# A change to a kernel

A Trainium2 kernel in Tile for eight cores. Each change is traced through the code before it is run; then its result is given, and at the end why.

## The inputs

From the reference program:

~~~python
D_MODEL = 2048
BATCH = 1
SEQ = 256
DEPTH = 2
N_MIXERS = 2
PLE_DIM = 256
D_FF = ((8 * D_MODEL // 3 + 255) // 256) * 256
EPS = 1e-6
GM_WIDTH = D_MODEL
GM_CHUNK = 128
GM_HEAD_DIM = 128
GM_HEADS = GM_WIDTH // GM_HEAD_DIM
S5_WIDTH = D_MODEL
S5_GROUP = 16
S5_GROUPS = S5_WIDTH // S5_GROUP
S5_STATE = 64
DT_MIN = 1e-3
DT_MAX = 1e-1
N_A = (DEPTH + 1) // 2
N_B = DEPTH // 2
kernel_name = "hybrid_gmlp_s5_interleaved_trunk"
~~~

## The kernel

This version passes the check below. Parts that the changes do not touch are left out, as marked.

~~~python
import math
import concourse.bass as bass
import concourse.tile as tile
from concourse import mybir
BF = mybir.dt.bfloat16
F32 = mybir.dt.float32
HF = mybir.dt.float16
AF = mybir.ActivationFunctionType
OP = mybir.AluOpType
AX = mybir.AxisListType
C8 = ("core_a", "core_b", "hbm")
D = 2048
FF = 704
# ... lines 14 to 46 left out
class K:
# ... lines 48 to 52 left out
    def wload(self, out, in_, free=False):
# ... lines 54 to 63 left out
        if prev is not None and not free:
# ... lines 65 to 67 left out
                mybir.DependencyInfo(mybir.DependencyClass.Sync, mybir.DependencyReason.DATA),
                reason="weight pacing")
        self.wd.append((d, n))
        return d
    def mm(self, ps, pairs, start=True, stop=True):
        n = len(pairs)
        for i, (l, r) in enumerate(pairs):
            self.nc.tensor.matmul(ps, l, r, start=start and i == 0, stop=stop and i == n - 1)
    def ts(self, out, in0, s1, op0, s2=None, op1=None, eng=None, **kw):
        e = eng or self.nc.vector
        if op1 is None:
            e.tensor_scalar(out=out, in0=in0, scalar1=s1, scalar2=None, op0=op0, **kw)
        else:
            e.tensor_scalar(out=out, in0=in0, scalar1=s1, scalar2=s2, op0=op0, op1=op1, **kw)
    def tt(self, out, a, b, op, eng=None):
        (eng or self.nc.vector).tensor_tensor(out=out, in0=a, in1=b, op=op)
    def stt(self, out, a, s, b, op0, op1, **kw):
        self.nc.vector.scalar_tensor_tensor(out=out, in0=a, scalar=s, in1=b, op0=op0, op1=op1, **kw)
    def act(self, out, in_, f, scale=1.0, **kw):
        self.nc.scalar.activation(out=out, in_=in_, func=f, scale=scale, **kw)
def bc(ap, shape):
    return ap.to_broadcast(list(shape))
_V = lambda d, e=0.0: ([("V", d)], [], e)
PREP = (
    [([("A", 1.5)], ["vc", "st1"], 0.0), ([("V", 0.4), ("A", 0.2)], [], 0.0), _V(0.5, 0.2), ([("V", 0.5), ("A", 1.6)], [], 0.0),
     _V(0.35, 1.6), _V(0.8), ([("V", 1.0), ("A", 2.0)], [], 0.0), _V(0.6, 0.6), _V(0.7), _V(1.0), _V(0.9), _V(0.9),
     ([("A", 1.3)], [], 0.0)]
    + [([("V", 0.6)], ["br1", "bxz"], 1.3), _V(0.65), _V(0.65), _V(0.65), _V(0.6), _V(0.65), _V(0.65), _V(0.65)]
    + [([("V", 0.2), ("A", 0.8)], ["cr", "xcz"], 0.0), ([("P", 0.5), ("A", 0.5)], [], 0.0), ([("A", 0.3), ("V", 0.2)], [], 0.0)]
    + 2 * [_V(0.6), _V(0.65), _V(0.65), _V(0.65)]
# ... lines 98 to 125 stand in the diff
        self.by, self.after = {}, {}
    def add(self, label, fn, ops=(), after=(), at=0.0, prio=0):
        assert label not in self.by, label
        self.by[label], self.after[label] = fn, [x for x, _ in after]
    def load(self, label, fn, dur, nbytes, after=(), free=False):
        self.add(label, fn, after=[(x, 0) for x in after])
    def order(self):
        seen, out = set(), []
        for label in ORDER:
            if label[0] == "~":
                out.append((label, lambda n=int(label[1:]): self.fill(n)))
                continue
            assert all(x in seen for x in self.after[label]), label
            seen.add(label)
            out.append((label, self.by[label]))
        assert len(seen) == len(self.by)
        return out
def bc(ap, shape):
    return ap.to_broadcast(list(shape))
def kernel(tc, ins, outs):
    k = K(tc, ins, outs[0])
    PS = bass.MemoryType.PSUM
    with tc.tile_pool(name="cst", bufs=1) as cst, tc.tile_pool(name="wts", bufs=1) as wts, \
         tc.tile_pool(name="act", bufs=1) as actp, tc.tile_pool(name="tmp", bufs=2) as tmp, \
         tc.tile_pool(name="s5t", bufs=1) as s5p, \
         tc.tile_pool(name="pf", bufs=6, space=PS) as pf, \
         tc.tile_pool(name="psm", bufs=2, space=PS) as psm, \
         tc.manual_schedule():
        build(k, cst, wts, actp, tmp, s5p, pf, psm)
def build(k, cst, wts, actp, tmp, s5p, pf, psm):
    tc, nc, ins, out = k.tc, k.nc, k.ins, k.out
    V, A, G, T, S = nc.vector, nc.scalar, nc.gpsimd, nc.tensor, nc.sync
# ... lines 158 to 162 left out
    w8t = lambda name: wts.tile([128, 16, 256], BF, name=name, tag="w8", bufs=4)
    xin = [s5p.tile([128, D], BF, name=f"xin{h}", tag=f"big{h}") for h in range(2)]
    VRa = cst.tile([16, 128], BF, name="VRa")
    VRb = cst.tile([14, 128], BF, name="VRb")
    VRc = cst.tile([40, 128], BF, name="VRc")
    LDr = cst.tile([40, 2], BF, name="LDr")
    oneb = cst.tile([128, 128], BF, name="oneb")
    V.memset(oneb[:], 1.0)
    V.memset(VRc[:], 0.0)
    idf = cst.tile([128, 128], F32, name="idf")
    G.memset(idf[:], 1.0)
    G.affine_select(out=idf[:], in_=idf[:], pattern=[[-1, 128]], compare_op=OP.is_equal, fill=0.0,
                    base=0, channel_multiplier=1)
    idb = cst.tile([128, 128], BF, name="idb")
    V.tensor_copy(out=idb[:], in_=idf[:])
    idh = cst.tile([128, 128], HF, name="idh")
    V.tensor_copy(out=idh[:], in_=idf[:])
    A.dma_start(out=VRa[:], in_=nm[0].rearrange("(r c) -> r c", c=128))
    k.wload(xin[0][:], X[0:128, :], free=True)
    warm = cst.tile([128, 1], F32, name="warm")
    k.act(warm[:], oneb[:, 0:1], AF.Gelu_apprx_tanh)
    pid = nc.sync.partition_id()
    own = lambda n=256, base=0: bass.ds(pid * n + base, n)
    A.dma_start(out=VRb[10:12, :], in_=t16(ins["gm_ln_g"][:]))
    A.dma_start(out=VRb[12:14, :], in_=t16(ins["gm_ln_b"][:]))
    A.dma_start(out=VRb[2:6, :], in_=t16(ins["norm_ffn"][:]))
    A.dma_start(out=VRb[6:10, :], in_=t16(ins["norm_ple"][:]))
    wsr = tmp.tile([128, 2, 128], BF, name="wsr", tag="k1", bufs=7)
    bsb = tmp.tile([128, 2, 128], BF, name="bsb", tag="k1", bufs=7)
    xown = tmp.tile([128, 2, 256], BF, name="xown", tag="k1", bufs=7)
    Braw = s5p.tile([128, 2, 8, 16], BF, name="Braw")
    Craw = s5p.tile([128, 2, 2, 64], BF, name="Craw")
    praw = cst.tile([128, 2, 2, 256], BF, name="praw", tag="praw")
    wpj = wts.tile([128, 2, 2, 256], BF, name="wpj")
    gfb = cst.tile([128, 256], BF, name="gfb")
    G.dma_start(out=VRc[0:2, :], in_=t16(ins["s5_d"][:]))
    G.dma_start(out=VRc[16:24, :], in_=ins["s5_a_re"][0].rearrange("(r g) p -> r (g p)", g=2))
    G.dma_start(out=VRc[24:32, :], in_=ins["s5_a_im"][0].rearrange("(r g) p -> r (g p)", g=2))
# ... lines 201 to 216 stand in the diff
            if q == 0 and o == 0:
                W13[l].append(wts.tile([128, 4, 2 * FF], BF, name=f"w13_{l}{c}", tag=f"w13_{c}"))
            return W13[l][c][:, 2 * q:2 * q + 2, o:o + n], src[:, 4 * c + 2 * q:4 * c + 2 * q + 2, 0:n]
        for q in range(2):
            ld(f"w13_{l}{c}{q}a", lambda q=q: piece(q, 0, v1, FF), after if q == 0 else (), nbytes=360448)
            ld(f"w13_{l}{c}{q}b", lambda q=q: piece(q, 768, v3, 640), nbytes=327680)
# ... lines 223 to 234 stand in the diff
                box[key] = w8t(name)
            return box[key]
        return get
    def fill(n):
        ps = psm.tile([128, 128], F32, name="fill", tag="sm")
        for _ in range(n):
            T.matmul(ps[:], oneb[:], oneb[:], start=True, stop=True)
    P.fill = fill
    gwin = kp(ins["gm_w_in"][0])
    s5b = {}
    ld8("gmv", lambda i: gmv, gwin, own(256, D), free=True)
    ld("xin1", lambda: (xin[1][:], X[128:256, :]), free=True, nbytes=524288)
    ld("vrb", lambda: (VRb[0:2, :], nm[1][own()].rearrange("(r c) -> r c", c=128)), dur=0.01)
    ld("wsr", lambda: (wsr[:], ins["gm_w_s"][0].rearrange("h t s -> t h s")), dur=0.36)
    ld("bsb", lambda: (bsb[:], ins["gm_b_s"][0].partition_broadcast(128)), dur=0.2)
    ld8("gmu", lambda i: gmu, gwin, own(256, 0))
    ld("xown", lambda: (xown[:], X.rearrange("(h p) c -> p h c", p=128)[:, :, own()]), dur=0.4)
    ld8("gmo", lambda i: gmo, kp(ins["gm_w_out"][0]))
    for c in range(3):
        ld_w13(0, c)
    ld("br0", lambda: (Braw[:, 0], ins["s5_b_re"][0].rearrange("(r g) p c -> (g p) r c", g=2)), dur=0.45)
    ld("br1", lambda: (Braw[:, 1], ins["s5_b_im"][0].rearrange("(r g) p c -> (g p) r c", g=2)), dur=0.45)
    ld("cr0", lambda: (Craw[:, 0], ins["s5_c_re"][0].rearrange("(m g) c p -> (g c) m p", m=2)), dur=0.18)
    ld("cr", lambda: (Craw[:, 1], ins["s5_c_im"][0].rearrange("(m g) c p -> (g c) m p", m=2)), dur=0.18)
    ld_w13(0, 3)
    ld_w2(0)
    ld("praw", lambda: (praw[:], ins["p"][:].rearrange("l o (h t) c -> t (l o) h c", t=128)), nbytes=262144)
    ld("wpj", lambda: (wpj[:], ins["ple_w_proj"][:].rearrange("l (t p) c -> p l t c", p=128)), nbytes=262144)
    ld("gfb", lambda: (gfb[:], ins["norm_final"][0:256].partition_broadcast(128)), dur=0.2)
    ld8("ple0", late8(PLE, 0, "ple0"), kp(ins["ple_w_gate"][0]))
    ld8("s5i", late8(s5b, 0, "s5i"), kp(ins["s5_w_in"][0]), after=["v1"])
    ld8("s5o1", late8(s5o, 1, "s5o1"), kp(ins["s5_w_out"][0]), own(256, D), after=["u1"])
    ld8("s5o0", late8(s5o, 0, "s5o0"), kp(ins["s5_w_out"][0]), own(256, 0), after=["go12"])
    for c in range(4):
        ld_w13(1, c, after=[f"f00c{c}2", f"f01c{c}2"] if c < 3 else ["f0020", "f0120"])
    ld_w2(1, after=["w2_003", "w2_013"])
    ld8("ple1", late8(PLE, 1, "ple1"), kp(ins["ple_w_gate"][1]), after=["pl02", "pl12"])
# ... lines 272 to 282 left out
    def prep_vt():
        ps = psm.tile([128, 16], BF, name=f"p_{k.lbl}", tag="sm")
        T.transpose(ps[:], VRa[:], idb[0:16, 0:16])
        V.tensor_copy(out=VT[:], in_=ps[:])
    def prep_vb():
        ps = psm.tile([128, 14], BF, name=f"p_{k.lbl}", tag="sm")
        T.transpose(ps[:], VRb[:], idb[0:14, 0:14])
# ... lines 290 to 293 left out
    def prep_vc():
        V.tensor_copy(out=VRc[32:40, :].rearrange("r (g p) -> r g p", g=2),
                      in_=bc(LDr[32:40, :].unsqueeze(2), [8, 2, 64]))
        ps = psm.tile([128, 40], BF, name=f"p_{k.lbl}", tag="sm")
        T.transpose(ps[:], VRc[:], idb[0:40, 0:40])
        V.tensor_copy(out=VC[:], in_=ps[:])
    AGT = [[actp.tile([128, 8 * 258], HF, name=f"agb{h}{i}") for i in range(2)] for h in range(2)]
    AGB = [[t[:, 0:2048].rearrange("p (j r t) -> p j r t", r=8, j=2) for t in u] for u in AGT]
    FIN = [u[1][:].bitcast(BF).rearrange("p (r c) -> p r c", r=8) for u in AGT]
# ... lines 303 to 306 left out
    with tc.collective(replica_groups=GROUPS, shared_outs=shared, sems=nsem) as cc:
# ... lines 308 to 312 left out
        R = {}
# ... lines 314 to 318 left out
        vt, ut = [None, None], [None, None]
        WcT = cst.tile([128, 2, 128], BF, name="WcT")
        Tb = cst.tile([128, 2, 128], F32, name="Tb")
        pT = cst.tile([128, 2, 2, 256], BF, name="pT")
# ... lines 323 to 333 left out
        def trans(h, b):
            ps = pf.tile([128, 8, 128], BF, name=f"p_{k.lbl}", tag="f")
            for i in range(8):
                T.transpose(ps[:, i, :], xin[h][:, (8 * b + i) * 128:(8 * b + i + 1) * 128], idb[:])
# ... lines 338 to 342 left out
        def stat0(h):
            ss = tmp.tile([128, 1], F32, name="ss")
            k.act(AGT[h][1][:, 0:D].bitcast(BF), xin[h][:], AF.Square, accum_out=ss[:])
            R["ss", h] = ss
        def stat0_b(h):
            ss = R["ss", h]
            k.ts(ss[:], ss[:], 1.0 / D, OP.mult, EPS, OP.add)
            rr = tmp.tile([128, 1], F32, name="rr0")
            k.tt(rr[:], ss[:], mhalf[:], OP.pow, eng=G)
            r0[h] = rr
        def bcast(rr, h):
            ps = psm.tile([128, 128], F32, name=f"p_{k.lbl}", tag="sm")
            T.matmul(ps[:], bc(rr[:], [128, 128]), idf[:], start=True, stop=True)
# ... lines 356 to 360 left out
        def res0(h):
            ps = psm.tile([128, 2, 128], BF, name=f"p_{k.lbl}", tag="sm")
            for j in range(2):
                T.transpose(ps[:, j, :], xown[:, h, 128 * j:128 * j + 128], idb[:])
# ... lines 365 to 371 left out
        def gm_v(h):
            ps = pf.tile([128, 256], F32, name=f"p_{k.lbl}", tag="f")
            k.mm(ps[:], [(hT[h][:, i, :], gmv[:, i, :]) for i in range(16)])
            R["v", h] = ps
        def gm_v_e(h):
# ... lines 377 to 383 left out
            k.ts(pay[:], st[:], 1.0 / D, OP.mult)
            vt[h] = v_
# ... lines 386 to 389 left out
        def gm_u(h):
            ps = pf.tile([128, 2, 128], F32, name=f"p_{k.lbl}", tag="f")
            for j in range(2):
                k.mm(ps[:, j, :], [(gmu[:, i, 128 * j:128 * j + 128], hT[h][:, i, :]) for i in range(16)])
# ... lines 394 to 400 left out
        def prep_ws():
            bss = f1("bss")
            k.ts(bss[:], bsb[:], S_UV, OP.mult)
            ps = psm.tile([128, 2, 128], BF, name=f"p_{k.lbl}", tag="sm")
            for j in range(2):
                T.transpose(ps[:, j, :], wsr[:, j, :], idb[:])
            V.tensor_copy(out=WcT[:], in_=ps[:])
            G.affine_select(out=WcT[:], in_=WcT[:], pattern=[[0, 2], [1, 128]], compare_op=OP.is_ge,
                            fill=0.0, base=0, channel_multiplier=-1)
            return bss
        def prep_ws2(bss):
            ps2 = psm.tile([128, 2, 128], F32, name=f"p_{k.lbl}", tag="sm")
            T.matmul(ps2[:], oneb[:], WcT[:], start=True, stop=True)
# ... lines 414 to 416 left out
        def gm_ln(h):
# ... lines 418 to 423 left out
            rs = tmp.tile([128, 1], F32, name="rs")
            k.tt(rs[:], va[:], mhalf[:], OP.pow, eng=G)
            R["ln", h] = ms, rs
        def gm_ln_b(h):
            ms, rs = R["ln", h]
            vn = tmp.tile([128, 256], HF, name="vn")
            k.ts(vn[:], vt[h][:], ms[:, 0:1], OP.subtract, rs[:], OP.mult)
            vn_[h] = vn
        def gm_mix(h):
            vn = vn_[h]
            ps = psm.tile([128, 2, 128], F32, name=f"p_{k.lbl}", tag="sm")
            for j in range(2):
                T.matmul(ps[:, j, :], vn[:, 128 * j:128 * j + 128], WcT[:, j, :], start=True, stop=True)
# ... lines 437 to 445 left out
        def sq_res(h):
            XSQ[h] = tmp.tile([128, 2, 128], BF, name="xsq")
# ... lines 448 to 452 left out
        def send_stats_x(h, si):
            ps = R["st", h]
            pay = actp.tile([128, 1], F32, name=f"stp{h}{si}")
            k.ts(pay[:], ps[:], S_X[si] ** 2 / D, OP.mult, EPS / 8 * S_X[si] ** 2, OP.add)
            ag(STB[h][si][:], pay[:], "R p c -> S p R c")
        RR = {}
        def recv_rr(h, si):
# ... lines 460 to 462 left out
            k.tt(rr[:], ms[:], mhalf[:], OP.pow, eng=G)
            RR[h, si] = rr
        def recv_rb(h, si):
            RB[h, si] = bcast(RR[h, si], h)
        def gm_out_e(h, j):
            ps = PS_[h]
            if j == 0:
                R["xg", h], R["go", h] = xgtile(h), ps
            k.stt(R["xg", h][:, j, :], ps[:, j, :], gu_ffn[0][:, j:j + 1], xpg[h][:, j, :], OP.mult, OP.add)
        def gm_out_r(h):
            ps = R["go", h]
            xn = acttile(h)
            k.stt(xn[:], ps[:], UP, xres[h][:], OP.mult, OP.add)
            xres[h] = xn
            sq_res(h)
            mk_xpg(h, g_ple[0])
        ffb, fps = {}, {}
        def ffn_tiles(l, b):
            if b < 2:
                return [(2 * ii + s, 768 * s + 128 * (2 * b + ii)) for ii in range(2) for s in range(2)]
            return [(0, 512), (1, 768 + 512), (2, 640)]
        def ffn_mm(l, h, b, tiles, ks, buf):
            if (l, h, b) not in fps:
                fps[l, h, b] = [pf.tile([128, 4, 128], F32, name=f"p_{k.lbl}", tag="f"), True]
            ent = fps[l, h, b]
            for slot, c in tiles:
                for kk in ks:
                    w = W13[l][kk // 4]
                    T.matmul(ent[0][:, slot, :], w[:, kk % 4, c:c + 128], kslice(buf, kk),
                             start=ent[1], stop=kk == 15, skip_group_check=True)
                    ent[1] = False
        def ffn_act(l, h, b, si):
            ps = fps[l, h, b][0]
# ... lines 496 to 502 stand in the diff
            rbb = bc(rb[:].unsqueeze(1), [128, n, 128])
            ar, br, th = f1("ar"), f1("br"), f1("th")
            k.tt(ar[:, 0:n], pv[:, 0:n, 0, :], rbb, OP.mult)
            if b == 2:
                k.tt(ar[0:64, 1], ps[0:64, 2, :], rb[0:64, :], OP.mult)
                k.stt(br[0:64, 1], ps[64:128, 2, :], S_FF, rb[64:128, :], OP.mult, OP.mult)
            regs = [(slice(0, 128), slice(0, n))] + ([(slice(0, 64), slice(1, 2))] if b == 2 else [])
            for pp, q in regs:
                k.act(th[pp, q], ar[pp, q], AF.Tanh, scale=0.5)
            k.stt(br[:, 0:n], pv[:, 0:n, 1, :], S_FF, rbb, OP.mult, OP.mult)
# ... lines 513 to 518 stand in the diff
            if b == 0:
                asrc[l, h] = actp.tile([128, 2, 8, 128], HF, name="as", tag=f"hT{h}")
# ... lines 521 to 532 stand in the diff
            ps, src = R["w2", h, b]
            dst = src[:, j, rs[0]:rs[0] + 4]
            if b % 2 == 0:
                A.copy(out=dst, in_=ps[:])
            else:
                V.tensor_copy(out=dst, in_=ps[:])
        def ffn_out_x(l, h, j, abuf):
            ag(abuf[:, j], asrc[l, h][:, j], "R p S t -> S p R t", kind="rearrange")
        T3 = {}
        def ffn_red(l, h, j, abuf):
            av = abuf[:, j]
            t1 = tmp.tile([128, 4, 128], HF, name=f"d_{k.lbl}", tag="k1", bufs=7)
            t2 = tmp.tile([128, 2, 128], HF, name="t2", tag="k1", bufs=7)
            if j == 0:
                T3[h] = (f1("t3"), xgtile(h))
            t3, xg = T3[h]
            k.tt(t1[:], av[:, 0:4], av[:, 4:8], OP.add)
            k.tt(t2[:], t1[:, 0:2], t1[:, 2:4], OP.add)
            k.tt(t3[:, j], t2[:, 0], t2[:, 1], OP.add)
            k.stt(xg[:, j, :], t3[:, j, :], gu_ple[l][:, j:j + 1], xpg[h][:, j, :], OP.mult, OP.add)
            R["xg", h] = xg
        def ffn_red_r(h, gnext):
            t3 = T3[h][0]
            xn = acttile(h)
            k.stt(xn[:], t3[:], UP, xres[h][:], OP.mult, OP.add)
            xres[h] = xn
            sq_res(h)
            if gnext is not None:
                mk_xpg(h, gnext)
        def mk_pg(h):
            R["pg", h] = pg = f1("ppg")
            for j in range(2):
                k.ts(pg[:, j, :], pp0[h][:, j, :], g_mix1[:, j:j + 1], OP.mult)
        def prep_pT(l):
            ps = psm.tile([128, 2, 256], BF, name=f"p_{k.lbl}", tag="sm")
            for kt in range(2):
                for h in range(2):
                    T.transpose(ps[:, kt, 128 * h:128 * h + 128], praw[:, l, h, 128 * kt:128 * kt + 128], idb[:])
            A.copy(out=pT[:, l], in_=ps[:])
        def prep_pp0(h):
            ps = psm.tile([128, 2, 128], F32, name=f"p_{k.lbl}", tag="sm")
            for j in range(2):
                k.mm(ps[:, j, :], [(wpj[:, 0, kt, 128 * j:128 * j + 128], pT[:, 0, kt, 128 * h:128 * h + 128])
# ... lines 576 to 579 left out
        def prep_pp1(h):
            ps = psm.tile([128, 256], F32, name=f"p_{k.lbl}", tag="sm")
            k.mm(ps[:], [(pT[:, 1, kt, 128 * h:128 * h + 128], wpj[:, 1, kt, :]) for kt in range(2)])
# ... lines 583 to 585 left out
        def ple0(h, j, si_in):
# ... lines 587 to 591 left out
            (ar, th, t1), xg, pg = R["pa", h], R["xg", h], R["pg", h]
            k.tt(ar[:, j], ps[:, j], rb[:], OP.mult)
            k.act(th[:, j], ar[:, j], AF.Tanh, scale=0.5)
# ... lines 595 to 606 left out
        def mm_feat(h, ph, w, buf):
            if ph == 0:
                PS_[h] = pf.tile([128, 2, 128], F32, name=f"p_{k.lbl}", tag="f")
            for j in ((0, 1) if ph == 0 else (ph - 1,)):
                for i in range(0 if ph == 0 else 1, 16, 2):
                    T.matmul(PS_[h][:, j, :], w[:, i, 128 * j:128 * j + 128], kslice(buf, i),
                             start=ph == 0 and j == 0 and i == 0, stop=i == 15, skip_group_check=True)
        TAB = {}
        Zt, US, PB, PY, PP = {}, {}, {}, {}, {}
        def s5_u(h, j, si):
# ... lines 617 to 622 left out
            for q in (1, 0, 2, 3):
                r = slice(32 * q, 32 * q + 32)
# ... lines 625 to 634 left out
        def s5_kl(h):
            u_ = US[h]
            psY = pf.tile([128, 2, 4, 32], F32, name=f"p_{k.lbl}", tag="f")
            first = True
            for m in range(2):
                uf = u_[:, m].rearrange("p s k -> p (s k)")
                for lag in range(4):
                    T.matmul(psY[:, m, lag:4, :].rearrange("p s k -> p (s k)"),
                             TAB["KL"][:, m, lag, :], uf[:, 0:32 * (4 - lag)], start=first, stop=False,
                             skip_group_check=True)
                    first = False
            PY[h] = psY
        def s5_scan(h, m):
            gm = slice(4 * m, 4 * m + 4)
# ... lines 649 to 681 left out
        def s5_c(h, m):
            P1, P2 = PP[h, m]
            psY, XC = PY[h], TAB["XC"]
            for s in range(4):
                for (ty, src, ri) in ((0, P1, 0), (1, P1, 1), (0, P2, 1), (1, P2, 0)):
                    for q in range(4):
                        T.matmul(psY[32 * q:32 * q + 32, m, s, :], XC[:, ty, m, s, 32 * q:32 * q + 32],
                                 src[:, ri, q, :], start=False,
                                 stop=(ri == 0 and ty == 1), skip_group_check=True,
                                 tile_position=(0, 32 * q))
# ... lines 692 to 696 left out
        def s5_gate(h):
            th, t0 = f1("sth"), f1("st0")
# ... lines 699 to 701 left out
        def s5_val(h, j):
            g = g_ffn[1]
            if j == 0:
                R["t1", h], R["xg", h] = f1("st1"), xgtile(h)
# ... lines 706 to 715 left out
        def ple1_t(h):
            ps = psm.tile([128, 256], F32, name=f"p_{k.lbl}", tag="sm")
            for j in range(2):
                T.transpose(ps[:, 128 * j:128 * j + 128], xres[h][:, j, :], idf[:])
            X5[h] = tmp.tile([128, 256], F32, name="x5t", tag="k1", bufs=7)
            A.copy(out=X5[h][:], in_=ps[:])
        def ple1(h, ph, buf):
# ... lines 723 to 726 left out
        def ple1_e(h, si):
# ... lines 728 to 737 left out
            pay = actp.tile([128, 258], BF, name=f"fpay{h}")
# ... lines 739 to 741 left out
            k.tt(pay[:, 0:256], x6[:], gfb[:], OP.mult)
            k.ts(pay[:, 256:258].bitcast(F32), ss[:], 1.0 / D, OP.mult, EPS / 8, OP.add)
# ... lines 744 to 746 left out
            ag(FIN[h].bitcast(mybir.dt.uint16), pay[:].bitcast(mybir.dt.uint16), "R p c -> S p R c")
        def final(h):
            ms = tmp.tile([128, 1], F32, name=f"d_{k.lbl}", tag="fms")
            sv_ = FIN[h][:, :, 256:258].bitcast(F32)
            V.tensor_reduce(out=ms[:], in_=sv_.rearrange("p r c -> p c r"), axis=AX.X, op=OP.add)
            rr = tmp.tile([128, 1], F32, name="frr")
            k.tt(rr[:], ms[:], mhalf[:], OP.pow, eng=G)
            o = actp.tile([128, 8, 256], BF, name="o", tag=f"hT{h}")
            for q in range(2):
                k.ts(o[:, 4 * q:4 * q + 4, :], FIN[h][:, 4 * q:4 * q + 4, 0:256], rr[:], OP.mult)
                S.dma_start(out=out[0, 128 * h:128 * h + 128, 1024 * q:1024 * q + 1024],
                            in_=o[:, 4 * q:4 * q + 4, :].rearrange("p r c -> p (r c)"))
        M = 0.0665
        BIG, HALF, SMALL = ("D", 1.46), ("D", 0.75), ("D", 0.02)
        def pe(n):
            return ("P", n * M)
        def seq(label, fn, ops, after, at=0.0, prio=-1):
            P.add(label, fn, ops, after, at, prio)
        def sends(lab, h, pieces, gbuf):
            for j in range(2):
                seq(f"{lab}{h}{j}", lambda j=j: send(h, j, gbuf), [("G", 0.1), HALF],
                    [(pieces[j], 0)] + ([(f"{lab}{h}0", 0)] if j else []))
        def mms(lab, h, key, w, gbuf, src, need):
            for ph in range(3):
                seq(f"{lab}{h}{ph}", lambda ph=ph: mm_feat(key, ph, w(), gbuf), [pe(16 if ph == 0 else 8)],
                    [(f"{src}{h}0", 0), (need, 0)] if ph == 0 else
                    [(f"{src}{h}1", 0), (f"{lab}{h}0", 0)] if ph == 1 else [(f"{lab}{h}1", 0)])
        BX = s5p.tile([128, 2, 4, 8, 2, 16], HF, name="BX", tag="big0")
        XC = s5p.tile([128, 2, 4, 8, 2, 16], HF, name="XC")
        qm, lo, io = masks(k, s5p)
# ... lines 777 to 783 stand in the diff
        seq("vt", prep_vt, [("P", 0.1), ("V", 0.1)], [], 3.75)
        seq("vb", prep_vb, [("P", 0.1), ("V", 0.6)], [("vt", 0), ("vrb", 0)])
        seq("vc", prep_vc, [("V", 0.1), ("P", 0.1), ("V", 0.1)], [("vt", 0)], 5.0)
        seq("ws1", lambda: bss.append(prep_ws()), [("V", 0.2), ("P", 0.15), ("V", 0.2), ("G", 0.3)],
            [("vt", 0), ("wsr", 0), ("bsb", 0)])
        seq("ws2", lambda: prep_ws2(bss[0]), [("P", 0.1), ("V", 0.6)], [("ws1", 0), ("vb", 0)])
        for h in range(2):
            H = lambda f, *a: (lambda: f(h_, *a))
            for b in range(2):
                seq(f"tr{h}{b}", lambda h=h, b=b: trans(h, b), [("P", 0.86 if h == 0 else 0.6)],
                    [("xin1", 0)] if h else [("vt", 0)], 0)
                seq(f"te{h}{b}", lambda h=h, b=b: trans_e(h, b), [("V", 1.12)], [(f"tr{h}{b}", 0), ("vt", 0)])
            seq(f"st{h}", lambda h=h: stat0(h), [("A", 2.0)], [("xin1", 0)] if h else [], 0 if h else 3.75)
            seq(f"sq{h}", lambda h=h: stat0_b(h), [("V", 0.1), ("G", 0.5)], [(f"st{h}", 0)])
            seq(f"v{h}", lambda h=h: gm_v(h), [("P", 2.9 if h == 0 else 2.2)], [(f"te{h}0", 0), (f"te{h}1", 0), ("gmv", 0)])
            seq(f"ve{h}", lambda h=h: gm_v_e(h), [("A", 0.85), ("V", 0.1)], [(f"v{h}", 0), (f"sq{h}", 0)])
            seq(f"lnx{h}", lambda h=h: gm_v_x(h), [("G", 0.1), SMALL], [(f"ve{h}", 0)])
            seq(f"rbi{h}", lambda h=h: rb_in(h), [("P", 0.3), ("A", 0.16)], [(f"v{h}", 0), (f"sq{h}", 0)])
            seq(f"u{h}", lambda h=h: gm_u(h), [pe(32)], [(f"te{h}0", 0), (f"te{h}1", 0), ("gmu", 0)], 0, 0)
            seq(f"ue{h}", lambda h=h: gm_u_e(h), [("V", 0.34), ("A", 0.31)], [(f"u{h}", 0), (f"rbi{h}", 0)])
            seq(f"res{h}", lambda h=h: res0(h), [("P", 0.2), ("A", 0.26), ("V", 0.4)], [("xown", 0), ("u1", 0), ("vb", 0)], 0, 1)
            seq(f"ln{h}", lambda h=h: gm_ln(h), [("V", 0.45), ("G", 0.55)], [(f"lnx{h}", 0)])
            seq(f"lnb{h}", lambda h=h: gm_ln_b(h), [("V", 0.32)], [(f"ln{h}", 0)])
            seq(f"mix{h}", lambda h=h: gm_mix(h), [("P", 0.2)], [(f"lnb{h}", 0), ("ws1", 0)])
            for j in range(2):
                seq(f"mixe{h}{j}", lambda h=h, j=j: gm_mix_e(h, j), [("V", 0.4)],
                    [(f"mix{h}", 0), ("ws2", 0), (f"ue{h}", 0)] if j == 0 else [(f"mixe{h}0", 0)])
            sends("mixx", h, (f"mixe{h}0", f"mixe{h}1"), AGB[h][0])
            mms("go", h, h, lambda: gmo, AGB[h][0], "mixx", "gmo")
            for j in range(2):
                seq(f"goe{h}{j}", lambda h=h, j=j: gm_out_e(h, j), [("V", 0.26)],
# ... lines 815 to 818 left out
            def stats(si, resd, bcst=True):
                seq(f"ss{h}{si}", lambda h=h: send_stats(h, si), [("P", 0.05)], [(resd, 0)])
                seq(f"sx{h}{si}", lambda h=h: send_stats_x(h, si), [("V", 0.07), ("G", 0.1), SMALL], [(f"ss{h}{si}", 0)])
                seq(f"rr{h}{si}", lambda h=h: recv_rr(h, si), [("V", 0.08), ("G", 0.51)], [(f"sx{h}{si}", 0)])
                if bcst:
                    seq(f"rb{h}{si}", lambda h=h: recv_rb(h, si), [("P", 0.25), ("A", 0.16)], [(f"rr{h}{si}", RBD)])
            for l in range(2):
                gin = AGB[h][1] if l == 0 else AGB[h][0]
                abuf, gbuf = (AGB[h][0], AGB[h][1]) if l == 0 else (AGB[h][1], AGB[h][0])
                si = 0 if l == 0 else 3
                stats(si, resd)
                c1 = 12 if l == 0 else 0
                last, fp = sent[1], h
                for c in range(c1 // 4):
                    for b in range(3):
                        lab = f"f{l}{h}c{c}{b}"
                        seq(lab, lambda l=l, h=h, b=b, c=c, buf=gin:
                            ffn_mm(l, h, b, ffn_tiles(l, b), range(4 * c, 4 * c + 4), buf),
                            [pe(4 * (4 if b < 2 else 3))], [(last, 0), (f"w13_{l}{c}", 0)], 0, fp)
                        last = lab
                for b in range(3):
                    tl = ffn_tiles(l, b)
                    ks = range(c1, 16)
                    groups = [(tl, ks)] if c1 else [([t], ks) for t in tl]
                    if c1 == 0 and b == 0:
                        groups = [(tl, range(0, 16, 2)), (tl, range(1, 16, 2))]
                        last = sent[0]
                    for gi, (tg, kr) in enumerate(groups):
                        lab = f"f{l}{h}{b}{gi}"
                        seq(lab, lambda l=l, h=h, b=b, tg=tg, kr=kr, buf=gin: ffn_mm(l, h, b, tg, kr, buf),
                            [pe(len(tg) * len(kr))], [(last, 0), (f"w13_{l}3", 0)] +
                            ([(sent[1], 0)] if c1 == 0 and b == 0 and gi else []), 0, fp)
                        last = lab
                    seq(f"fa{l}{h}{b}", lambda l=l, h=h, b=b, si=si: ffn_act(l, h, b, si),
# ... lines 853 to 859 stand in the diff
                    last = lab
                    if b % 2:
                        seq(f"wx{l}{h}{b // 2}", lambda l=l, h=h, b=b, abuf=abuf: ffn_out_x(l, h, b // 2, abuf),
                            [("G", 0.1), HALF], [(f"we{l}{h}{b - 1}", 0), (f"we{l}{h}{b}", 0)])
                for j in range(2):
                    seq(f"red{l}{h}{j}", lambda l=l, h=h, j=j, abuf=abuf: ffn_red(l, h, j, abuf),
                        [("V", 1.35)], [(f"wx{l}{h}{j}", 0)] + ([(f"red{l}{h}0", 0)] if j else []))
                sends(f"rex{l}", h, (f"red{l}{h}0", f"red{l}{h}1"), gbuf)
                seq(f"rer{l}{h}", lambda l=l, h=h: ffn_red_r(h, g_mix1 if l == 0 else None),
                    [("V", 0.75), ("A", 0.2)] if l == 0 else [("V", 0.35), ("A", 0.31)], [(f"red{l}{h}1", 0)])
                si += 1
                stats(si, f"rer{l}{h}", l == 0)
                if l == 1:
                    seq(f"x5{h}", lambda h=h: ple1_t(h), [("P", 0.43), ("A", 0.26)], [(f"rer{l}{h}", 0)])
                    for ph in range(2):
                        seq(f"l1{h}{ph}", lambda h=h, gbuf=gbuf, ph=ph: ple1(h, ph, gbuf), [("P", 1.1)],
                            [(f"rex{l}{h}{ph}", 0), ("ple1", 0) if ph == 0 else (f"l1{h}0", 0)])
                    seq(f"le{h}", lambda h=h, si=si: ple1_e(h, si), [("V", 0.07), ("A", 0.4), ("V", 0.85), ("A", 0.01), ("V", 0.5)],
                        [(f"l1{h}1", 0), (f"x5{h}", 0), (f"rr{h}{si}", 0), (f"pp1{h}", 0), ("gfb", 0)])
                    seq(f"lx{h}", lambda h=h: ple1_x(h), [("G", 0.1), BIG], [(f"le{h}", 0)])
                    seq(f"fin{h}", lambda h=h: final(h), [("V", 0.1), ("G", 0.5), ("V", 0.8), ("D", 1.6)], [(f"lx{h}", 0)])
                    continue
                seq(f"pg{h}", lambda h=h: mk_pg(h), [("V", 0.4)], [(f"rer{l}{h}", 0), (f"pp0{h}", 0)])
                mms("pl", h, h, lambda: PLE[0], AGB[h][1], f"rex{l}", "ple0")
                for j in range(2):
                    seq(f"pe{h}{j}", lambda h=h, j=j: ple0(h, j, 1), [("V", 0.2), ("A", 0.2), ("V", 0.53)],
                        [(f"pl{h}{j + 1}", 0), (f"rb{h}1", 0), (f"pg{h}", 0)] + ([(f"pe{h}0", 0)] if j else []))
                sends("plx", h, (f"pe{h}0", f"pe{h}1"), AGB[h][0])
                seq(f"plr{h}", lambda h=h: ple0_r(h), [("V", 1.1), ("A", 0.2)], [(f"pe{h}1", 0)])
                stats(2, f"plr{h}")
                mms("si", h, h, lambda: s5b[0], AGB[h][0], "plx", "s5i")
                for j in range(2):
                    seq(f"su{h}{j}", lambda h=h, j=j: s5_u(h, j, 2), [("V", 0.65)],
                        [(f"si{h}{j + 1}", 0), (f"rb{h}2", 0), (f"uz{h}", 0)] + ([(f"su{h}0", 0)] if j else []))
                    seq(f"sb{h}{j}", lambda h=h, j=j: s5_bu(h, j), [("P", 0.5)],
                        [(f"su{h}{j}", 0), ("prep", 0)] + ([(f"sb{h}0", 0)] if j else []))
                    seq(f"sc{h}{j}", lambda h=h, j=j: s5_scan(h, j), [("V", 2.6 if h == 0 else 3.3)],
                        [(f"sb{h}{j}", 0)] + ([(f"sc{h}0", 0)] if j else []) + ([(f"sc0{j}", 0)] if h else []))
                seq(f"sk{h}", lambda h=h: s5_kl(h), [("P", 0.45)], [(f"su{h}1", 0), ("prep", 0)])
# ... lines 899 to 904 left out
                mms("sg", h, h, lambda: s5o[1], AGB[h][1], "syx", "s5o1")
                seq(f"sga{h}", lambda h=h: s5_gate(h), [("A", 0.31), ("V", 0.2)], [(f"sg{h}2", 0)])
                mms("sv", h, (h, "v"), lambda: s5o[0], AGB[h][1], "syx", "s5o0")
# ... lines 908 to 913 left out
        for l in range(2):
            seq(f"pT{l}", lambda l=l: prep_pT(l), [("P", 0.3), ("A", 0.5)], [("praw", 0)], 0, 2)
        for h in range(2):
            seq(f"pp0{h}", lambda h=h: prep_pp0(h), [("P", 0.3), ("A", 0.3)], [("pT0", 0), ("wpj", 0), (f"mixe{h}1", 0)], 0, 2)
            seq(f"pp1{h}", lambda h=h: prep_pp1(h), [("P", 0.3), ("A", 0.3)], [("pT1", 0), ("wpj", 0), (f"mixe{h}1", 0)], 0, 2)
        last = "ue1"
        for i, (ops, aft, early) in enumerate(PREP):
            lab = "prep" if i == len(PREP) - 1 else f"prep{i}"
            seq(lab, lambda: next(gen, None), ops, [(last, -early)] + [(x, 0) for x in aft], 0,
                -1 if ops and ops[0][0] == "P" else 4)
            last = lab
        for k.lbl, fn in P.order():
            fn()
def masks(k, s5p):
    G = k.nc.gpsimd
# ... lines 929 to 931 left out
    G.memset(qm[:], 1.0)
    G.affine_select(out=qm[:], in_=qm[:], pattern=[[-32, 4]], compare_op=OP.is_ge, fill=0.0, base=0,
                    channel_multiplier=1)
    G.affine_select(out=qm[:], in_=qm[:], pattern=[[32, 4]], compare_op=OP.is_ge, fill=0.0, base=31,
                    channel_multiplier=-1)
    G.affine_select(out=lo[:], in_=qm[:], pattern=[[32, 4]], compare_op=OP.is_ge, fill=0.0, base=15,
                    channel_multiplier=-1)
    G.iota(io[:], pattern=[[1, 33]], base=0, channel_multiplier=0, allow_small_or_imprecise_dtypes=True)
    return qm, lo, io
def prep_s5(k, cst, s5p, tmp, psm, par, Braw, Craw, idb, idh, idf, s5d, TAB, BX, XC, qm, lo, io):
    nc = k.nc
    V, A, G, T = nc.vector, nc.scalar, nc.gpsimd, nc.tensor
# ... lines 944 to 948 left out
        return tmp.tile([128, 4, 8, 16], dt, name="s5w", tag="k2", bufs=4)
# ... lines 950 to 1002 left out
    nr, w1, w2 = t([8]), t([8]), t([8])
# ... lines 1004 to 1008 left out
    k.tt(w2[:], AI, AI, OP.mult)
    k.tt(w1[:], w1[:], w2[:], OP.add)
# ... lines 1011 to 1034 left out
    G.memset(RT[:, :, :, 0:1], 0.0)
# ... lines 1036 to 1044 left out
    for ri, (x, y_, op) in enumerate(((Mr, Mi, OP.subtract), (Mi, Mr, OP.add))):
# ... lines 1046 to 1050 left out
        for g in range(2):
            pp = slice(64 * g, 64 * g + 64)
            k.tt(BX[pp, ri, :, :, g, :], s1[pp], s2[pp], op)
            yield
    V.tensor_reduce(out=fm[:, 0:1], in_=lo[:], axis=AX.X, op=OP.add)
    k.ts(fm[:, 1:2], fm[:, 0:1], -1.0, OP.mult, 1.0, OP.add)
    Cm = t([2, 2, 2, 64], BF)
# ... lines 1058 to 1060 left out
    psc = psm.tile([128, 2, 2, 128], BF, name=f"p_{k.lbl}", tag="sm")
    for ri in range(2):
        for m in range(2):
            T.transpose(psc[:, ri, m, :], Cm[:, ri, m].rearrange("p g s -> p (g s)"), idb[:])
    CT = t([2, 2, 128], BF)
    A.copy(out=CT[:], in_=psc[:])
    yield
    nCi = t([2, 128], BF)
    A.mul(out=nCi[:], in_=CT[:, 1], mul=-1.0)
    Cc = t([2, 8, 16], BF)
# ... lines 1071 to 1073 left out
    for ty, (x, y_) in enumerate(((Lr, Li), (Li, Lr))):
# ... lines 1075 to 1079 left out
        for g in range(2):
            pp = slice(64 * g, 64 * g + 64)
# ... lines 1082 to 1089 left out
    for m in range(2):
        psb = psm.tile([128, 2, 4, 128], HF, name=f"p_{k.lbl}", tag="sm")
        for ri in range(2):
            for j in range(4):
                T.transpose(psb[:, ri, j, :], BXf[:, ri, j, 4 * m:4 * m + 4, :].rearrange("p q f -> p (q f)"), idh[:])
# ... lines 1095 to 1111 left out
~~~

## The check

Each version is built for the chip and then run in the instruction-level simulator with its race detector on. The run must end, and the outputs must be finite and agree with the reference within bounds. A version can fail by a data race, a semaphore race, a deadlock, NaN or inf, wrong values, a read of memory that it has not written, or a refusal by the build. The simulator fills memory that was never written with NaN and refuses most reads of bytes that still belong to an earlier tile. Tile gives a tile its slot at its first write; tiles of one tag take their slots in the order in which the code first writes them, while other ready work may be reordered; a deadlock over slots is found when the kernel is built.

## Change 1, to the kernel above

~~~diff
--- before.py
+++ after.py
@@ -98,28 +98,30 @@
     + [([("P", 0.6), ("A", 1.1)], [], 0.0), ([("P", 0.6), ("A", 1.1)], [], 1.1)]
     + [([("P", 1.1), ("V", 0.8)], [], 1.1), ([("P", 1.1), ("V", 0.8)], [], 0.7), ([], [], -0.5)])
 ORDER = """
-gmv_0 ~26 vt tr01 st0 gmv te01 tr00 te00 xin1 vc vrb v0 gmu_0 tr10 tr11 sq0 te10 ve0 vb gmu lnx0 w13_000a te11 wsr st1
-gmo_0 ln0 bsb rbi0 w13_000b sq1 xown u0 w13_001a gmo lnb0 ue0 w13_001b v1 ws1 w13_00 ve1 w13_010a rbi1 ~4 ws2 w2_0k0
-mix0 mixe00 u1 lnx1 mixx00 mixe01 ln1 ue1 lnb1 ~9 mix1 mixe10 mixx01 prep0 res1 w13_010b go00 res0 wz w13_011a mixx10
-go01 prep1 w13_011b go02 goe00 gox00 br0 goe01 mixe11 mixx11 w13_01 go10 w13_020a prep2 uz0 prep3 ~30 go11 gox01
-w13_020b go12 gor0 goe10 prep4 gox10 goe11 f00c00 w13_021a w13_021b f00c01 gor1 prep5 prep6 f00c02 ~10 f00c10 w13_02
-ss00 gox11 sx00 prep7 prep8 xcz br1 prep9 prep10 bxz f00c11 cr0 w13_030a ss10 prep11 w13_030b prep12 w13_031a w13_031b
-sx10 f00c12 prep13 prep14 prep15 prep16 f01c00 f01c01 f01c02 f00c20 f01c10 w13_03 f01c11 cr rr00 rr10 prep17 w2_0k1
-f00c21 prep18 f00c22 rb00 prep19 w2_0k2 prep20 prep21 f0000 w2_0k3 w2_0k4 fa000 f0010 w2_0 f01c12 f01c20 fa001 prep22
-f0020 fa002 f01c21 praw prep23 w13_100a f01c22 w13_100b prep24 prep25 rb10 f0100 fa010 prep26 f0110 w2_000 we000 fa011
-f0120 w2_001 w2_002 w2_003 prep27 w13_101a we001 w13_101b fa012 wx000 wpj prep28 we003 we002 w2_010 w13_10 w2_011
-we010 prep29 red000 wx001 w2_012 red001 pT0 w13_110a we011 we012 rex000 ple0_0 w2_013 rer00 ple0 s5i_0 w13_110b prep30
-ss01 we013 wx010 pl00 wx011 w13_111a pp00 sx01 prep31 s5i ~4 prep32 red010 prep33 pg0 rex001 rr01 rex010 pl01 red011
-rb01 rer01 pe00 pl02 pp01 w13_111b ~5 ss11 w13_11 w13_120a sx11 pe01 plx00 s5o1_0 prep34 pl10 plr0 rex011 rr11 prep35
-pl11 pg1 ss02 rb11 sx02 pe10 pl12 plx01 s5o1 prep w13_120b w13_121a rr02 plx10 s5o0_0 si00 si01 pe11 uz1 s5o0 rb02
-plr1 su00 si02 ~12 ss12 pT1 w13_121b sb00 w13_12 sx12 si10 su01 sk0 sc00 sb01 plx11 ~7 sy00 w13_130a rr12 rb12 sye00
-sc01 pp10 w13_130b si11 syx00 si12 sy01 w13_131a su10 sb10 sg00 su11 w13_131b sk1 sv00 sye01 sc10 sb11 sc11 ~3 sy10
-syx01 sg01 sye10 sg02 w2_1k0 sv01 syx10 sga0 pp11 sv02 sy11 sv10 sye11 sve00 svx00 sg10 w13_13 f1000 syx11 sve01 sg11
-sv11 svr0 sg12 ple1_0 svx01 f1001 w2_1k1 ss03 f1010 sx03 f1011 sga1 sv12 sve10 f1012 f1013 f1020 f1021 rr03 svx10
-w2_1k2 sve11 rb03 w2_1k3 f1100 w2_1k4 svr1 fa100 ss13 f1022 svx11 fa101 f1101 sx13 ple1 fa102 w2_1 f1110 f1111 w2_100
-gfb f1112 f1113 rr13 rb13 fa111 fa110 f1120 we100 f1121 w2_101 f1122 w2_102 w2_103 we101 fa112 w2_110 w2_111 wx100
-we103 we102 red100 w2_112 we110 wx101 red101 rex100 we111 rer10 we112 w2_113 we113 wx110 rex101 ss04 x50 red110 l100
-wx111 l101 sx04 red111 rex110 rr04 rer11 rex111 ~21 ss14 sx14 l110 le0 x51 l111 rr14 le1 lx0 lx1 fin0 fin1
+gmv_0 vt tr01 st0 gmv te01 tr00 te00 xin1 vc vrb v0 gmu_0 gmu_1 tr10 tr11 sq0 te10 ve0 vb gmu_2 gmu lnx0 w13_000a te11
+wsr st1 gmo_0 gmo_1 ln0 bsb rbi0 w13_000b sq1 xown u0 w13_001a gmo_2 gmo lnb0 ue0 w13_001b v1 ws1 w13_00 ve1 w13_010a
+rbi1 ws2 w2_0k00 w2_0k01 mix0 mixe00 u1 lnx1 mixx00 mixe01 ln1 ue1 lnb1 mix1 mixe10 mixx01 prep0 res1 w13_010b go00
+res0 w13_011a mixx10 go01 prep1 w13_011b go02 goe00 gox00 br0 goe01 mixe11 mixx11 w13_01 go10 w13_020a prep2 uz0 prep3
+go11 gox01 w13_020b go12 gor0 goe10 prep4 gox10 goe11 f00c00 w13_021a w13_021b f00c01 gor1 prep5 prep6 f00c02 f00c10
+w13_02 ss00 gox11 sx00 prep7 prep8 xcz br1 prep9 prep10 bxz f00c11 cr0 w13_030a ss10 prep11 w13_030b prep12 w13_031a
+w13_031b sx10 f00c12 prep13 prep14 prep15 prep16 f01c00 f01c01 f01c02 f00c20 f01c10 w13_03 f01c11 cr rr00 rr10 prep17
+w2_0k10 w2_0k11 f00c21 prep18 f00c22 rb00 prep19 w2_0k20 w2_0k21 prep20 prep21 f0000 w2_0k30 w2_0k31 w2_0k40 w2_0k41
+fa000 f0010 w2_0t w2_0 f01c12 f01c20 fa001 prep22 f0020 fa002 f01c21 praw prep23 w13_100a f01c22 w13_100b prep24
+prep25 rb10 f0100 fa010 prep26 f0110 w2_000 we000 fa011 f0120 w2_001 w2_002 w2_003 prep27 w13_101a we001 w13_101b
+fa012 wx000 wpj prep28 we003 we002 w2_010 w13_10 w2_011 we010 prep29 red000 wx001 w2_012 red001 pT0 w13_110a we011
+we012 rex000 ple0_0 ple0_1 w2_013 rer00 ple0_2 ple0 s5i_0 s5i_1 w13_110b prep30 ss01 we013 wx010 pl00 wx011 w13_111a
+pp00 sx01 prep31 s5i_2 s5i prep32 red010 prep33 pg0 rex001 rr01 rex010 pl01 red011 rb01 rer01 pe00 pl02 pp01 w13_111b
+ss11 w13_11 w13_120a sx11 pe01 plx00 s5o1_0 s5o1_1 prep34 pl10 plr0 rex011 rr11 prep35 pl11 pg1 ss02 rb11 sx02 pe10
+pl12 plx01 s5o1_2 s5o1 prep w13_120b w13_121a rr02 plx10 s5o0_0 s5o0_1 si00 si01 pe11 uz1 s5o0_2 s5o0 rb02 plr1 su00
+si02 ss12 pT1 w13_121b sb00 w13_12 sx12 si10 su01 sk0 sc00 sb01 plx11 sy00 w13_130a rr12 rb12 sye00 sc01 pp10 w13_130b
+si11 syx00 si12 sy01 w13_131a su10 sb10 sg00 su11 w13_131b sk1 sv00 sye01 sc10 sb11 sc11 sy10 syx01 sg01 sye10 sg02
+w2_1k00 w2_1k01 sv01 syx10 sga0 pp11 sv02 sy11 sv10 sye11 sve00 svx00 sg10 w13_13 f1000 syx11 sve01 sg11 sv11 svr0
+sg12 ple1_0 ple1_1 svx01 f1001 w2_1k10 w2_1k11 ss03 f1010 sx03 f1011 sga1 sv12 sve10 f1012 f1013 f1020 f1021 rr03
+svx10 w2_1k20 w2_1k21 sve11 rb03 w2_1k30 w2_1k31 f1100 w2_1k40 w2_1k41 svr1 fa100 ss13 f1022 svx11 fa101 f1101 sx13
+ple1_2 ple1 fa102 w2_1t w2_1 f1110 f1111 w2_100 gfb f1112 f1113 rr13 rb13 fa111 fa110 f1120 we100 f1121 w2_101 f1122
+w2_102 w2_103 we101 fa112 w2_110 w2_111 wx100 we103 we102 red100 w2_112 we110 wx101 red101 rex100 we111 rer10 we112
+w2_113 we113 wx110 rex101 ss04 x50 red110 l100 wx111 l101 sx04 red111 rex110 rr04 rer11 rex111 ss14 sx14 l110 le0 x51
+l111 rr14 le1 lx0 lx1 fin0 fin1
 """.split()
 class Plan:
     def __init__(self):
@@ -201,16 +203,17 @@
     G.dma_start(out=LDr[32:40, :], in_=ins["s5_log_dt"][0].rearrange("(r g) -> r g", g=2))
     gmv, gmu, gmo = w8t("gmv"), w8t("gmu"), w8t("gmo")
     W13, W2, PLE, s5o, s5i = {0: [], 1: []}, {0: [], 1: []}, {}, {}, []
-    w2pad = wts.tile([128, D], BF, name="w2pad")
     def ld(label, mk, after=(), dur=None, free=False, nbytes=None):
         P.load(label, lambda: k.wload(*mk(), free=free), dur if dur is not None else nbytes / 329800.0,
                nbytes if nbytes is not None else int(dur * 329800), after, free)
     def ld8(name, get, view, cols=None, after=(), free=False):
-        for i in range(2):
-            ld(f"{name}_{i}" if i == 0 else name,
-               lambda i=i: (get(i)[:, 8 * i:8 * i + 8, :],
-                            view[:, 8 * i:8 * i + 8, cols if cols is not None else slice(0, 256)]),
-               after if i == 0 else (), free=free, nbytes=524288)
+        n = 2 if free else 4
+        w = 16 // n
+        for i in range(n):
+            ld(f"{name}_{i}" if i < n - 1 else name,
+               lambda i=i: (get(i)[:, w * i:w * i + w, :],
+                            view[:, w * i:w * i + w, cols if cols is not None else slice(0, 256)]),
+               after if i == 0 else (), free=free, nbytes=1048576 // n)
     def ld_w13(l, c, after=()):
         v1, v3 = kp(ins["ffn_w1"][l]), kp(ins["ffn_w3"][l])
         def piece(q, o, src, n):
@@ -223,12 +226,20 @@
         ld(f"w13_{l}{c}", lambda: (W13[l][c][:, :, FF:768], v3[:, 4 * c:4 * c + 4, 640:FF]), dur=0.36)
     def ld_w2(l, after=()):
         v = ins["ffn_w2"][l]
-        def piece(i):
-            W2[l].append(wts.tile([128, D], BF, name=f"w2_{l}{i}", tag=f"w2_{i}"))
-            return W2[l][i][:], v[128 * i:128 * i + 128, :]
+        def piece(i, e):
+            if e == 0:
+                W2[l].append(wts.tile([128, D], BF, name=f"w2_{l}{i}", tag=f"w2_{i}"))
+            return W2[l][i][:, 1024 * e:1024 * e + 1024], v[128 * i:128 * i + 128, 1024 * e:1024 * e + 1024]
         for i in range(5):
-            ld(f"w2_{l}k{i}", lambda i=i: piece(i), after if i == 0 else (), nbytes=524288)
-        ld(f"w2_{l}", lambda: (W2[l].append(w2pad) or w2pad[0:64, :], v[640:704, :]), ["wz"], nbytes=262144)
+            for e in range(2):
+                ld(f"w2_{l}k{i}{e}", lambda i=i, e=e: piece(i, e), after if i + e == 0 else (), nbytes=262144)
+        def tail(e):
+            if e == 0:
+                W2[l].append(wts.tile([128, 4, 2, 128], BF, name=f"w2_{l}t", tag="w2_t"))
+            return W2[l][5][64 * e:64 * e + 64], \
+                v[640:704, :].rearrange("p (g e r) -> p g e r", g=4, e=2)[:, :, e, :].rearrange("p g (s c) -> p g s c", s=2)
+        for e in range(2):
+            ld(f"w2_{l}" if e else f"w2_{l}t", lambda e=e: tail(e), nbytes=131072)
     def late8(box, key, name):
         def get(i):
             if i == 0:
@@ -496,7 +507,6 @@
             rb = RB[h, si]
             if (l, h) not in ffb:
                 ffb[l, h] = actp.tile([128, 6, 128], HF, name="ff", tag=f"ff{h}")
-                V.memset(ffb[l, h][64:128, 5, :], 0.0)
             ff = ffb[l, h]
             n = 2 if b < 2 else 1
             pv = ps[:].rearrange("p (i s) t -> p i s t", s=2)
@@ -513,6 +523,8 @@
             for pp, q in regs:
                 k.stt(ar[pp, q], th[pp, q], 1.0, ar[pp, q], OP.add, OP.mult)
                 k.tt(ff[pp, 2 * b + q.start:2 * b + q.stop, :], ar[pp, q], br[pp, q], OP.mult)
+            if b == 2:
+                k.tt(ff[64:128, 5, :], ar[0:64, 1], br[0:64, 1], OP.mult)
         asrc = {}
         def ffn_out(l, h, b):
             j, rs = b // 2, range(4 * (b % 2), 4 * (b % 2) + 4)
@@ -521,12 +533,16 @@
             src = asrc[l, h]
             ps = pf.tile([128, 4, 128], F32, name=f"p_{k.lbl}", tag="f")
             first = True
-            for kk in range(6):
+            for kk in range(5):
                 for i, r in enumerate(rs):
                     c = 128 * (2 * r + j)
                     T.matmul(ps[:, i, :], W2[l][kk][:, c:c + 128], ffb[l, h][:, kk, :],
-                             start=first, stop=kk == 5, skip_group_check=True)
+                             start=first, stop=False, skip_group_check=True)
                     first = False
+            for i, r in enumerate(rs):
+                p0 = 64 * (r % 2)
+                T.matmul(ps[:, i, :], W2[l][5][p0:p0 + 64, r // 2, j, :], ffb[l, h][p0:p0 + 64, 5, :],
+                         start=False, stop=True, skip_group_check=True, tile_position=(p0, 0))
             R["w2", h, b] = ps, src
         def ffn_out_e(h, b):
             j, rs = b // 2, range(4 * (b % 2), 4 * (b % 2) + 4)
@@ -777,7 +793,6 @@
         gen = prep_s5(k, cst, s5p, tmp, psm, par, Braw, Craw, idb, idh, idf, s5d, TAB, BX, XC, qm, lo, io)
         seq("bxz", lambda: G.memset(BX[:], 0.0), [("G", 1.74)], [("tr01", 0.2), ("st0", 0), ("ln0", 0)])
         bss = []
-        seq("wz", lambda: G.memset(w2pad[64:128, :], 0.0), [("G", 1.74)], [])
         seq("xcz", lambda: G.memset(XC[:], 0.0), [("G", 1.74)], [])
         for h in range(2):
             seq(f"uz{h}", lambda h=h: G.memset(UZ[h][:], 0.0), [("G", 0.88)], [])
@@ -853,7 +868,7 @@
                         [("V", 0.68), ("A", 0.11), ("V", 0.8)], [(last, 0), (f"rb{h}{si}", 0)])
                 for b in range(4):
                     lab = f"w2_{l}{h}{b}"
-                    seq(lab, lambda l=l, h=h, b=b: ffn_out(l, h, b), [pe(24)],
+                    seq(lab, lambda l=l, h=h, b=b: ffn_out(l, h, b), [pe(22)],
                         [(last, 0), (f"w2_{l}", 0)] + [(f"fa{l}{h}{q}", 0) for q in range(3)], 0, fp)
                     seq(f"we{l}{h}{b}", lambda h=h, b=b: ffn_out_e(h, b), [("V", 0.6) if b % 2 else ("A", 0.48)],
                         [(lab, 0)])
~~~

### Trace

1. The hunks in order.
- ORDER: `~n` fills are dropped, `wz` goes, and labels appear for quarter loads (`gmu_1`, `gmu_2`, ...), half W2 pieces (`w2_0k00`, `w2_0k01`) and tails (`w2_0t`, `w2_1t`).
- Loads: `w2pad` is deleted, and `ld8` splits into 4 pieces, or 2 when `free`.
- `ld_w2`: each k-piece tile is filled by two column halves. A new tile `w2_{l}t` of [128,4,2,128] under tag `w2_t` replaces the padded sixth tile.
- `ffn_act`: the zero memset of `ff[64:128, 5]` goes, and a product is written there when b == 2.
- `ffn_out`: five full K=128 rounds, then four K=64 matmuls at `tile_position=(p0, 0)`, all into the same `ps` in tag `f`.
- `wz` is removed, and the estimate 24 becomes 22.

2. Do the labels still match `self.by`? `ld8` with n=4 gives `gmu_0, gmu_1, gmu_2, gmu`, and the order holds all four. The same holds for gmo, ple0, s5i, s5o1, s5o0 and ple1. `gmv` is free, so n=2 gives `gmv_0, gmv`, both present. `ld_w2` gives ten `k` labels, a `t` label and `w2_l`. For l=0 these are `w2_0k00` to `w2_0k41`, `w2_0t`, `w2_0`, and the l=1 set is complete too. `wz` is gone from the order, from `seq` and from the `after` list of the last load. `w2_1k00` asks for `w2_003` and `w2_013`, both earlier in the order. The asserts hold for these labels.

3. Do the split loads cover their tiles? With w=4, i=0 writes rows 0:4, i=1 writes 4:8, and i=3 writes 12:16 of 16. For W2, e=0 writes columns 0:1024 and e=1 writes 1024:2048. The tile is made at e=0 and `W2[l][i]` is indexed after the append, so k-tiles hold indices 0 to 4 and the tail gets index 5. `w2_0t` precedes `w2_0`, so the append comes before both uses. Readers in `ffn_out` come after `w2_l`, and every byte is written.

4. Does the tail view put the right columns in the right half? The source column is 512g + 256e + 128s + c. The reader takes partition half e = r % 2, g = r // 2 and s = j, which gives 128(2r + j) + c. For r=0, j=0 the column is 0. For r=3, j=1 it is g=1, e=1, s=1, which is 512+256+128 = 896 = 128·7. For r=7, j=1 it is 1536+256+128 = 1920 = 128·15. These equal the `c` of the full rounds. Both DMA sides are [64,4,2,128]. The layout is exact.

5. Is `w2_t` reuse for l=1 safe? It has one slot in a `bufs=1` pool, and `w2_1t` is first written after the layer-0 readers `w2_000` to `w2_013` stand in the order. Tile holds the new write for the release of the old tile, so no cycle shows. The tail needs 2 KiB per partition where `w2pad` took 4 KiB, so space falls.

6. Who writes `ff[64:128, 5]` now? At b == 2, n = 1 and `regs` holds (0:128, 0:1) and (0:64, 1:2). The second gives `ff[0:64, 5]` from `ar[0:64, 1]` and `br[0:64, 1]`. The added line reads those same two operands, both starting at partition 0, and writes partitions 64:128 in HF. Its inputs were finished by the preceding `stt` on `ar` and the earlier `stt` on `br`. Both SBUF inputs start in quadrant 0, so the Trainium skill's Vector hang rule for two inputs in different quadrants does not apply. An output in a different quadrant only makes the instruction held. The printed line `k.stt(br[0:64, 1], ps[64:128, 2, :], ...)` shows this engine already moving data across halves. The value equals the lower half, which is what p0=64 needs. All three `fa` labels precede `w2_`, so no unwritten byte is read.

7. Does accumulation in the tail hold? `ps` is [128,4,128] F32, 2048 bytes, one bank. The first matmul (kk=0, i=0) carries `start` and clears the bits of that bank; i=1..3 at kk=0 find clear bits and overwrite. Rounds kk=1..4 add. The tail has `start=False`, so it adds onto set bits. Contraction is 5·128 + 64 = 704 = FF. The arithmetic is right if the writes land.

8. What orders the four tail matmuls against each other? Take b=0, rs = 0..3. i=0: r=0, p0=0, `tile_position=(0, 0)`, K=64, columns 0:128 of `ps`. i=1: r=1, p0=64, `tile_position=(64, 0)`, columns 128:256. i=2: p0=0. i=3: p0=64. Each `lhsT` is 64 × 128, so each output spans partitions 0:128, which is all four quadrants of the one bank. Neighbours therefore alternate between row tile 0 and row tile 64 and write one bank × quadrant.

9. Can two of them run at once? The Trainium skill's tensor-engine page states that matmuls in different row groups run concurrently, with starts about 4 ns apart. Each streams 128 columns, about 53 ns warm, so i=0 and i=1 overlap. Is the queue order enough? The skill's PSUM page states that different row tiles may not access one PSUM bank at the same time, that software must synchronise them, and that two such TensorE writes of one tiling mode into one bank × quadrant raise `PSUM_COLLISION` at 4 or more fp32 columns. Here there are 128 columns.

10. Does Tile insert a wait? Between two TensorE instructions it relies on queue order only, and it names writes from different row tiles into one bank as the exception, to be avoided by giving each row tile its own PSUM tile. Here both row tiles share `ps`. `skip_group_check=True` concerns group checks and adds no wait. No other engine's access stands between i=0 and i=1. The disjoint columns do not help, because the conflict is by bank × quadrant.

11. Do the existing tiled matmuls share this shape? `s5_c` uses `(0, 32 * q)`, column tiles writing disjoint partitions 32q:32q+32, which is allowed. The operands of `s5_bu` are among lines left out and decide nothing here.

12. Pacing in `wload`: its inner lines are partly left out; the printed dependency is on an earlier load, so more and smaller loads give no visible cycle. The removed fills only wrote a private `psm` tile that nobody reads, so their loss frees slots without leaving a reader.

13. Weighing: labels, coverage, columns, the duplicated `ff` half and accumulation bits all close. What stays open is steps 8 to 10: every `ffn_out` call, in both layers and halves, issues back-to-back row tiles into one bank with nothing ordering them. It arises first at `w2_000`. The forecast is a PSUM bank conflict reported as a data race; the remaining doubt is whether the simulator treats in-order TensorE writes as ordered.

Verdict before the run: it fails with a data race (chance of passing: 30 in 100).

### Result

The version failed with a data race.

~~~text
concourse.bass_interp.WorkerRaceCondition: Worker process crashed during simulation: 1 (exit code 1), 2 (exit code 1), 3 (exit code 1), 4 (exit code 1), 5 (exit code 1), 6 (exit code 1), 8 (exit code 1)
Worker 1 raised bass_rust.PsumBankConflict: PSUM bank conflict (core 0): PE WRITE(p_w2_000_1166) and the earlier PE WRITE(p_w2_000_1166) both use PSUM bank 2, partitions 0-31, and nothing orders them: the earlier instruction is PE instruction #1154 and engine PE is only synchronized with PE instructions through #991. PSUM collision: two Tensor Engine matmuls from different row tiles (stationary operands at SBUF partitions 0 and 64, tiling mode 64x128) write the same PSUM bank quadrant (partitions 0-127 and 0-127) without ordering. The PE array runs different row tiles of one tiling mode concur [cut]
Prior Instruction I-1187 :  PE Matmult wait:S[DVE_88]>=132 out=[dt.float32@p_w2_000_1166_set:[[512, 128], [1, 128]]] in=[dt.float16@ff_982_set+640:[[768, 64], [1, 128]], dt.bfloat16@w2_0t_1007_set:[[1024, 64], [1, 128]]] start_tensor_calc=False stop_tensor_calc=True tile_size=(64, 128) tile_position=(0, 0) ldweights=False  layer=timed_kernel
Current Instruction I-1188 :  PE Matmult wait:S[DVE_88]>=133 out=[dt.float32@p_w2_000_1166_set+128:[[512, 128], [1, 128]]] in=[dt.float16@ff_982_set+49792:[[768, 64], [1, 128]], dt.bfloat16@w2_0t_1007_set+65536:[[1024, 64], [1, 128]]] start_tensor_calc=False stop_tensor_calc=True tile_size=(64, 128) tile_position=(64, 0) ldweights=False  layer=timed_kernel
Prior Instruction Traceback:
File "kernel.py", line 156, in kernel
build(k, cst, wts, actp, tmp, s5p, pf, psm)
File "kernel.py", line 941, in build
fn()
File "kernel.py", line 871, in <lambda>
seq(lab, lambda l=l, h=h, b=b: ffn_out(l, h, b), [pe(
~~~

## Why change 1 failed

Another version passed the same check. Against the failing version (the hunks that bear on the fault; one other is left out):

~~~diff
--- before.py
+++ after.py
@@ -235,9 +235,8 @@
                 ld(f"w2_{l}k{i}{e}", lambda i=i, e=e: piece(i, e), after if i + e == 0 else (), nbytes=262144)
         def tail(e):
             if e == 0:
-                W2[l].append(wts.tile([128, 4, 2, 128], BF, name=f"w2_{l}t", tag="w2_t"))
-            return W2[l][5][64 * e:64 * e + 64], \
-                v[640:704, :].rearrange("p (g e r) -> p g e r", g=4, e=2)[:, :, e, :].rearrange("p g (s c) -> p g s c", s=2)
+                W2[l].append(wts.tile([128, 1024], BF, name=f"w2_{l}t", tag="w2_t"))
+            return W2[l][5][64 * e:64 * e + 64, :], v[640:704, 1024 * e:1024 * e + 1024]
         for e in range(2):
             ld(f"w2_{l}" if e else f"w2_{l}t", lambda e=e: tail(e), nbytes=131072)
     def late8(box, key, name):
@@ -539,11 +538,14 @@
                     T.matmul(ps[:, i, :], W2[l][kk][:, c:c + 128], ffb[l, h][:, kk, :],
                              start=first, stop=False, skip_group_check=True)
                     first = False
-            for i, r in enumerate(rs):
-                p0 = 64 * (r % 2)
-                T.matmul(ps[:, i, :], W2[l][5][p0:p0 + 64, r // 2, j, :], ffb[l, h][p0:p0 + 64, 5, :],
-                         start=False, stop=True, skip_group_check=True, tile_position=(p0, 0))
             R["w2", h, b] = ps, src
+            if b % 2:
+                for i in range(4):
+                    for e in range(2):
+                        T.matmul(R["w2", h, b - 1 + e][0][:, i, :],
+                                 W2[l][5][64 * e:64 * e + 64, 256 * i + 128 * j:256 * i + 128 * j + 128],
+                                 ffb[l, h][64 * e:64 * e + 64, 5, :],
+                                 start=False, stop=True, skip_group_check=True, tile_position=(64 * e, 0))
         def ffn_out_e(h, b):
             j, rs = b // 2, range(4 * (b % 2), 4 * (b % 2) + 4)
             ps, src = R["w2", h, b]
@@ -868,10 +870,10 @@
                         [("V", 0.68), ("A", 0.11), ("V", 0.8)], [(last, 0), (f"rb{h}{si}", 0)])
                 for b in range(4):
                     lab = f"w2_{l}{h}{b}"
-                    seq(lab, lambda l=l, h=h, b=b: ffn_out(l, h, b), [pe(22)],
+                    seq(lab, lambda l=l, h=h, b=b: ffn_out(l, h, b), [pe(24 if b % 2 else 20)],
                         [(last, 0), (f"w2_{l}", 0)] + [(f"fa{l}{h}{q}", 0) for q in range(3)], 0, fp)
                     seq(f"we{l}{h}{b}", lambda h=h, b=b: ffn_out_e(h, b), [("V", 0.6) if b % 2 else ("A", 0.48)],
-                        [(lab, 0)])
+                        [(lab if b % 2 else f"w2_{l}{h}{b + 1}", 0)])
                     last = lab
                     if b % 2:
                         seq(f"wx{l}{h}{b // 2}", lambda l=l, h=h, b=b, abuf=abuf: ffn_out_x(l, h, b // 2, abuf),
~~~

The change packs the 64-row remainder of W2 into both partition halves and ends `ffn_out` with `for i, r in enumerate(rs):` and `p0 = 64 * (r % 2)`, each matmul writing `ps[:, i, :]` with `tile_position=(p0, 0)`. `ps` is 4·128 fp32 = 2048 bytes, one bank, and each output spans partitions 0-127. In `w2_000`, i=0 is row tile 0 (I-1187) and i=1 is row tile 64 (I-1188). They write columns 0:128 and 128:256 of bank 2 with no wait of PE on PE between them. The message refuses that pair.

The rule stands in the message and the Trainium skill's PSUM page: different row tiles of one tiling mode may not write one bank × quadrant at once, queue order is no protection there, and disjoint columns do not help.

The repair's `ffn_out` hunk runs the remainder when `if b % 2:` and sends `e` to `R["w2", h, b - 1 + e][0]`. Row tile 0 writes only the even block's bank, row tile 64 only the odd one's. The tail layout hunk gives each half the columns of its block, and `we` of an even block now follows `w2_{l}{h}{b + 1}`. This cures the fault. On a chip the same skill page gives error 1004 at four or more columns, so harm is expected there (not run).

The trace in hindsight. The forecast was right. Steps 8 to 10 decided it: alternating `p0`, one bank, no inserted wait. The result settles step 13's doubt whether in-order TensorE writes count as ordered: across row tiles of one tiling mode in one bank × quadrant they do not.



Step 12 rested on `wload` lines left out. Step 11 set `s5_bu` aside as unprinted. The recounts hold: 5·128 + 64 = 704, a 2 KiB tail against 4 KiB, column 896 for r=3, j=1. No second fault was named. The passing version keeps the split loads and the write to `ff[64:128, 5]`, so those closings stand in the simulator.

To carry over. When a change splits the contraction over row tiles through `tile_position`, check that matmuls of different row tiles of one tiling mode do not write one PSUM bank × quadrant without a wait or an explicit drain between them; disjoint columns of one bank in the same quadrants are not enough.
